# A change to a kernel

A Trainium2 kernel in Tile. Each change is traced through the code before it is run; then its result is given, and at the end why.

## The inputs

From the reference program:

~~~python
D_MODEL = 1024
BATCH = 1
SEQ = 256
DEPTH = 1
MIX_DIM = D_MODEL
HEAD_DIM = 64
ATTN_DIM = MIX_DIM // 2
N_ATTN_HEADS = ATTN_DIM // HEAD_DIM
POOL_DIM = MIX_DIM - ATTN_DIM
POOL_WINDOWS = (2, 4, 8, 16)
N_POOL_GROUPS = len(POOL_WINDOWS)
POOL_GROUP_DIM = POOL_DIM // N_POOL_GROUPS
Q_BLOCK = 128
IN_DIM = POOL_DIM + 3 * ATTN_DIM + N_ATTN_HEADS
N_EXPERT_GROUPS = 4
EXPERTS_PER_GROUP = 8
TOP_K = 2
D_EXPERT = D_MODEL // 2
PLE_DIM = 256
EPS = 1e-6
kernel_name = "hybrid_pool_fox_hmoe_ple"
_drawn_inputs = setup_inputs
def setup_inputs(seed: int = 0) -> dict:
    key = jax.random.key(seed)
    ks = jax.random.split(key, 24)
    L, D, H = DEPTH, D_MODEL, N_ATTN_HEADS
    G, E, F = N_EXPERT_GROUPS, EXPERTS_PER_GROUP, D_EXPERT
    nrm = lambda k, shape, fan_in: jax.random.normal(k, shape, jnp.float32) * (fan_in ** -0.5)
    gain = lambda k, shape: 1.0 + 0.02 * jax.random.normal(k, shape, jnp.float32)
    return {
        "x": jax.random.normal(ks[0], (BATCH, SEQ, D), jnp.float32),
        "p": jax.random.normal(ks[1], (L, BATCH, SEQ, PLE_DIM), jnp.float32),
        "g_mix": gain(ks[2], (L, D)),
        "w_in": nrm(ks[3], (L, D, IN_DIM), D),
        "b_f": jnp.linspace(1.0, 4.0, H, dtype=jnp.float32)[None, :] + 0.1 * jax.random.normal(ks[4], (L, H), jnp.float32),
        "w_pool": nrm(ks[5], (L, N_POOL_GROUPS, POOL_GROUP_DIM, POOL_GROUP_DIM), POOL_GROUP_DIM),
        "s_pool": gain(ks[6], (L, POOL_DIM)),
        "w_out": nrm(ks[7], (L, MIX_DIM, D), MIX_DIM),
        "g_ffn": gain(ks[8], (L, D)),
        "w_grp": nrm(ks[9], (L, D, G), D),
        "b_grp": 0.01 * jax.random.normal(ks[10], (L, G), jnp.float32),
        "w_rt": nrm(ks[11], (L, D, G * E), D),
        "b_rt": 0.01 * jax.random.normal(ks[12], (L, G * E), jnp.float32),
        "w_e_gate": nrm(ks[13], (L, G, E, D, F), D),
        "w_e_up": nrm(ks[14], (L, G, E, D, F), D),
        "w_e_down": nrm(ks[15], (L, G, E, F, D), F),
        "g_ple": gain(ks[16], (L, D)),
        "w_ple_gate": nrm(ks[17], (L, D, D), D),
        "w_ple_proj": nrm(ks[18], (L, PLE_DIM, D), PLE_DIM),
        "g_final": gain(ks[19], (D,)),
    }
def setup_inputs(seed=0):
    import zlib
    import numpy as np
    out = dict(_drawn_inputs(seed))
    spreads = {}
    factors = {'s_pool': 2.706,
     'b_grp': 8.0,
     'b_rt': 17.559,
     'g_ple': 64.0,
     'g_final': 8.009,
     'g_ffn': 3.869}
    for name, (base, spread) in spreads.items():
        noise = np.random.default_rng([zlib.crc32(name.encode()), seed]).standard_normal(out[name].shape)
        drawn = base * np.exp(spread * noise) if base else spread * noise
        out[name] = __import__('jax').numpy.asarray(drawn.astype(out[name].dtype))
    for name, factor in factors.items():
        out[name] = (out[name] * factor).astype(out[name].dtype)
    return out
~~~

## The kernel

This version passes the check below. Parts that the changes do not touch are left out, as marked.

~~~python
from contextlib import ExitStack
import concourse.bass as bass
import concourse.tile as tile
from concourse import mybir
from concourse.masks import make_identity
from concourse._compat import with_exitstack
F32 = mybir.dt.float32
F32R = mybir.dt.float32r
BF = mybir.dt.bfloat16
I32 = mybir.dt.int32
U32 = mybir.dt.uint32
AF = mybir.ActivationFunctionType
ALU = mybir.AluOpType
AX = mybir.AxisListType
PSUM = bass.MemoryType.PSUM
NEG = -1.0e30
EPS = 1e-6
WINDOWS = (2, 4, 8, 16)
@with_exitstack
def layer_kernel(ctx, tc, x, p, g_mix, w_in, b_f, w_pool, s_pool, w_out, g_ffn, w_grp, b_grp,
                 w_rt, b_rt, w_e_gate, w_e_up, w_e_down, g_ple, w_ple_gate, w_ple_proj, g_final, out):
    nc = tc.nc
    T, D = 256, 1024
    HD = 64
    NE, CAP = 32, 32
    const = ctx.enter_context(tc.tile_pool(name="const", bufs=1))
    big = ctx.enter_context(tc.tile_pool(name="big", bufs=1))
    wk = ctx.enter_context(tc.tile_pool(name="wk", bufs=1))
    st = ctx.enter_context(tc.tile_pool(name="st", bufs=1))
    psA = ctx.enter_context(tc.tile_pool(name="psA", bufs=2, space=PSUM))
    psB = ctx.enter_context(tc.tile_pool(name="psB", bufs=4, space=PSUM))
    def acc(name):
        return psA.tile([128, 512], F32, tag="acc", name=name)
    def tb_(name):
        return psA.tile([128, 512], F32, tag="t", name=name)
    def bankB(name):
        return psB.tile([128, 512], F32, tag="b", name=name)
    def region(i, name, dt=F32):
        return big.tile([128, 2048], dt, tag=f"R{i}", name=name)
    def halves(ids, name, rows):
        ts = [big.tile([128, 1024], F32, tag=f"R{i}", name=f"{name}{z}")
              .rearrange("p (k c) -> p k c", k=rows // 2) for z, i in enumerate(ids)]
        return ts, lambda r: ts[r // (rows // 2)][:, r % (rows // 2), :]
    def quarter(i, name, dt=F32):
        return big.tile([128, 1024], dt, tag=f"Q{i}", name=name)
    X = big.tile([128, 2, D], F32, tag="X", name="X")
    x_v = x[0].rearrange("(b p) d -> p b d", p=128)
    win_v = w_in[0].rearrange("(p k) c -> p k c", k=8)
    def by_cols(i, name, c0):
        ws = []
        for ch in range(2):
            w = region(i + ch, f"{name}{ch}").rearrange("p (k c) -> p k c", k=8)
            nc.sync.dma_start(w, win_v[:, :, c0 + 256 * ch:c0 + 256 * ch + 256])
            ws.append(w)
        return ws
    w_v = [t for kh in range(2) for t in halves((f"{8 + kh}a", f"{8 + kh}b"), f"w_v{kh}", 4)[0]]
    def load_v(k2):
        nc.sync.dma_start(w_v[k2], win_v[:, 2 * k2:2 * k2 + 2, 1536:2048])
    gm = const.tile([128, 8], F32, name="gm")
# ... lines 60 to 69 left out
    rows = const.tile([1, 44], F32, name="rows")
# ... lines 71 to 74 left out
    BD = region(7, "BD")
# ... lines 76 to 78 left out
    gf = const.tile([128, 8], F32, name="gf")
    nc.sync.dma_start(gf, g_ffn[0].rearrange("(p k) -> p k", k=8))
    gfn = const.tile([128, 2, 4], F32, name="gfn")
    nc.sync.dma_start(gfn, g_ffn[0].rearrange("(h p k) -> p h k", h=2, k=4))
    gp = const.tile([128, 4, 2], F32, name="gp")
    nc.sync.dma_start(gp, g_ple[0].rearrange("(q p k) -> p q k", q=4, k=2))
    wr = const.tile([128, 2, 4, 36], F32, name="wr")
# ... lines 86 to 94 left out
    ident = const.tile([128, 128], F32, name="ident")
    make_identity(nc, ident)
    ones = const.tile([128, 128], F32, name="ones")
    nc.gpsimd.memset(ones, 1.0)
    def rsqrt_steps(dst, sa, sb, name):
        t = st.tile([128, 3], F32, tag="rs", bufs=3, name=name)
# ... lines 101 to 119 left out
    def run(*steps):
        steps = list(steps)
        while steps:
            steps = [g for g in steps if next(g, run) is not run]
    def rsqrt(*args):
        run(rsqrt_steps(*args))
    def sumsq(dst, src, name):
        junk = wk.tile([128, src.shape[1]], BF, tag="b", bufs=2, name=name)
        return nc.scalar.activation(junk, src, AF.Square, scale=D ** -0.5, accum_out=dst)
    def split(dst, src, parts=1):
        a = src.shape[1] if len(src.shape) == 3 else 1
        hi, lo = (dst[:, z * 1024:(z + 1) * 1024].rearrange("p (a b) -> p a b", a=a) for z in range(2))
        if a == 1:
            hi, lo = hi[:, 0, :], lo[:, 0, :]
        for i in range(parts):
            n = src.shape[1] // parts
            r = slice(i * n, (i + 1) * n)
            nc.scalar.copy(hi[:, r], src[:, r])
            nc.vector.tensor_tensor(lo[:, r], src[:, r], hi[:, r].bitcast(F32), op=ALU.subtract)
        return hi, lo
# ... lines 140 to 142 left out
    POOL_ORDER = (3, 2, 1, 0)
# ... lines 144 to 150 left out
    def split_upto(n):
        while nsplit[0] < min(n, len(pieces)):
            i = nsplit[0]
            nm, src = pieces[i]
            ready[nm] = split(region(2 + i % 3, "sp_" + nm, F32R), src, 2 if i == 0 else 1)
            nsplit[0] += 1
    ident_bf = const.tile([128, 128], BF, tag="bf0", name="ident_bf")
    nc.gpsimd.tensor_copy(ident_bf, ident)
    triu = const.tile([128, 128], F32, name="triu")
    nc.gpsimd.affine_select(triu, ones, pattern=[[1, 128]], compare_op=ALU.is_ge, fill=0.0,
                            base=0, channel_multiplier=-1)
    negm = const.tile([128, 128], BF, tag="bf1", name="negm")
# ... lines 163 to 166 left out
    rsel = const.tile([128, 4], F32, name="rsel")
    for s in range(4):
        nc.vector.tensor_reduce(rsel[:, s:s + 1], id4[:, :, s, :], axis=AX.XY, op=ALU.add)
    rone = const.tile([128, 1], F32, name="rone")
    nc.vector.tensor_add(rone, rsel[:, 1:2], rsel[:, 3:4])
    hsel = const.tile([128, 2, 4], F32, name="hsel")
    hone = const.tile([128, 2], F32, name="hone")
# ... lines 174 to 178 left out
    iou = const.tile([128, 32], U32, name="iou")
    nc.gpsimd.iota(iou, pattern=[[1, 32]], base=0, channel_multiplier=0)
    slot1 = const.tile([128, 32], F32, name="slot1")
    nc.gpsimd.iota(slot1, pattern=[[1, 32]], base=1, channel_multiplier=0,
                   allow_small_or_imprecise_dtypes=True)
    grev = const.tile([128, 4], F32, name="grev")
# ... lines 185 to 187 left out
    ramp = const.tile([128, 4, 16], F32, name="ramp")
# ... lines 189 to 195 left out
    in_order = ExitStack()
    in_order.enter_context(tc.manual_schedule(engines={mybir.EngineType.PE, mybir.EngineType.DVE,
                                                       mybir.EngineType.Activation}))
    aTh = region(0, "aTh", F32R).rearrange("p (k t) -> p k t", k=8)
    aTl = region(1, "aTl", F32R).rearrange("p (k t) -> p k t", k=8)
    def x_transposes(tb, kh):
        pt = (tb_ if kh else acc)(f"at{tb}{kh}")
        for k4 in range(4):
            nc.tensor.transpose(pt[:, k4 * 128:(k4 + 1) * 128], X[:, tb, 4 * kh + k4::8], ident)
        return pt.rearrange("p (k t) -> p k t", k=4), wk.tile([128, 4, 128], F32, tag="a", bufs=3, name=f"a32{tb}{kh}")
    def x_gain(ats, tb, kh):
        pt, a32 = ats[tb, kh]
        nc.vector.tensor_tensor(a32, pt, gm[:, 4 * kh:4 * kh + 4, None].to_broadcast([128, 4, 128]), op=ALU.mult)
    def x_split(ats, tb, kh, eng=nc.vector):
        r = (slice(None), slice(4 * kh, 4 * kh + 4), slice(tb * 128, (tb + 1) * 128))
        nc.scalar.copy(aTh[r], ats[tb, kh][1])
        eng.tensor_tensor(aTl[r], ats[tb, kh][1], aTh[r].bitcast(F32), op=ALU.subtract)
    def mm3(o, l, r, first, last):
        for i, (a, b) in enumerate(((l[0], r[0]), (l[0], r[1]), (l[1], r[0]))):
            nc.tensor.matmul(o, lhsT=a, rhs=b, start=first and i == 0, stop=last and i == 2)
    ps_v = [bankB(f"ps_v{tb}") for tb in range(2)]
    def v_step(k2, tb):
        wh, wl = ready[f"v{k2}"]
        ts = slice(tb * 128, (tb + 1) * 128)
        for kk in range(2):
            k = 2 * k2 + kk
            mm3(ps_v[tb], (aTh[:, k, ts], aTl[:, k, ts]), (wh[:, kk, :], wl[:, kk, :]), k == 0, k == 7)
# ... lines 223 to 241 left out
    r1 = const.tile([128, 2], F32, name="r1")
    ss1 = st.tile([128, 2], F32, name="ss1")
# ... lines 244 to 256 left out
    V = big.tile([128, 1024], F32, tag="R5a", name="V").rearrange("p (b c) -> p b c", b=2)
    U = big.tile([128, 1024], F32, tag="R5b", name="U").rearrange("p (m t) -> p m t", m=4)
    for tb in range(2):
        nc.scalar.activation(V[:, tb, :], ps_v[tb], AF.Copy, scale=r1[:, tb:tb + 1])
    psf = tb_("ps_f")
    for k in range(8):
        for i, a in enumerate((aTh, aTl)):
            nc.tensor.matmul(psf[0:16, :T], lhsT=wfs[:, k].rearrange("p z c -> p (z c)"), rhs=a[:, k, :],
                             start=k == 0 and i == 0, stop=k == 7 and i == 1)
    psb = tb_("ps_b")
    nc.tensor.matmul(psb[:, :44], lhsT=ones[0:1, :], rhs=rows, start=True, stop=True)
    split_upto(6)
    dg = wk.tile([128, 2, 128], F32, tag="k", bufs=3, name="dg")
    for tb in range(2):
        nc.vector.tensor_scalar(dg[:, tb, :], ident, r1[:, tb:tb + 1], None, op0=ALU.mult)
    fT = wk.tile([16, T], F32, tag="k", bufs=3, name="fT")
    nc.vector.tensor_copy(fT, psf[0:16, :T])
    bB = const.tile([128, 44], F32, name="bB")
    nc.vector.tensor_copy(bB, psb[:, :44])
    QK = region(6, "QK").rearrange("p (z m t) -> p z m t", z=2, m=4)
    qT, kT = QK[:, 0], QK[:, 1]
    def feature_block(nm, m):
        ps = bankB(f"ps_{nm}{m}")
        wh, wl = ready[f"{nm}{m}"]
        for k in range(8):
            mm3(ps[:, :T], (wh[:, k, :], wl[:, k, :]), (aTh[:, k, :], aTl[:, k, :]), k == 0, k == 7)
        split_upto(nsplit[0] + 1)
        return ps
    def evacuate(ps, dst, m, scl=1.0):
        nc.vector.scalar_tensor_tensor(dst[:, m, :], ps[:, :T], scl, rB, op0=ALU.mult, op1=ALU.mult)
    cTh = [quarter(z, f"cTh{z}", F32R).rearrange("p (m t) -> p m t", m=4) for z in range(2)]
    cTl = [quarter(2, "cTl0", F32R).rearrange("p (m t) -> p m t", m=4)]
    def pool_group(g):
        u, src = U[:, g, :], U[:, g, :]
        for lv in range(g + 1):
            n = 1 << lv
            dst = BD[:, 512 + 256 * (lv % 2):768 + 256 * (lv % 2)]
            nc.gpsimd.tensor_copy(dst[:, 0:n], src[:, 0:n])
            nc.gpsimd.tensor_tensor(dst[:, n:T], src[:, n:T], src[:, 0:T - n], op=ALU.add)
            src = dst
        nc.gpsimd.tensor_tensor(src[:, 0:16], src[:, 0:16], ramp[:, g, :], op=ALU.mult)
        nc.gpsimd.tensor_scalar(src, src, 1.0 / WINDOWS[g], None, op0=ALU.mult)
        nc.gpsimd.tensor_tensor(u, src, u, op=ALU.subtract)
    def pool_map(g):
        ps = bankB(f"ps_y{g}")
        nc.tensor.matmul(ps[:, :T], lhsT=wpl[:, g, :], rhs=U[:, g, :], start=True, stop=True)
        nc.scalar.activation(cTh[0][:, g, :], ps[:, :T], AF.Copy, scale=sp[:, g:g + 1])
        nc.vector.scalar_tensor_tensor(cTl[0][:, g, :], ps[:, :T], sp[:, g:g + 1],
                                       cTh[0][:, g, :].bitcast(F32), op0=ALU.mult, op1=ALU.subtract)
    ps = [feature_block("u", POOL_ORDER[i]) for i in range(2)]
    pss = tb_("ps_s")
    nc.tensor.transpose(pss[:, 0:4], sprow, ident[0:4, 0:4])
    psr = tb_("ps_r")
    for tb in range(2):
        nc.tensor.matmul(psr[:, tb * 128:(tb + 1) * 128], lhsT=ones, rhs=dg[:, tb, :], start=True, stop=True)
    rB = wk.tile([128, T], F32, tag="k", bufs=3, name="rB")
    nc.vector.tensor_copy(rB, psr[:, :T])
    sp = const.tile([128, 4], F32, name="sp")
# ... lines 315 to 318 left out
    LF = wk.tile([128, 2, 4, 32], F32, tag="k", bufs=3, name="LF")
    nc.gpsimd.memset(LF, 0.0)
    warm = st.tile([1, 1], F32, name="warm")
    psz = tb_("ps_z")
    for tb in range(2):
        for z in range(2):
            nc.tensor.matmul(psz[:, tb * 8:tb * 8 + 8], lhsT=fT[:, tb * 128:(tb + 1) * 128],
                             rhs=ident[0:16, 8 * z:8 * z + 8], start=z == 0, stop=z == 1)
    fz = st.tile([128, 2, 8], F32, name="fz")
    for tb in range(2):
        nc.vector.scalar_tensor_tensor(fz[:, tb, :], psz[:, tb * 8:tb * 8 + 8], r1[:, tb:tb + 1],
                                       bB[:, 0:8], op0=ALU.mult, op1=ALU.add)
    fe = st.tile([128, 2, 8], F32, name="fe")
    nc.vector.scalar_tensor_tensor(fe, fz, -1.0, fz, op0=ALU.mult, op1=ALU.min)
    fm = st.tile([128, 2, 8], F32, name="fm")
# ... lines 334 to 349 left out
    evacuate(ps, qT, 0, HD ** -0.5)
    psc = tb_("ps_c")
    LFm = LF.rearrange("p b r j -> p b (r j)")
    nc.tensor.matmul(psc[:, 0:128], lhsT=LFm[:, 0, :], rhs=triu, start=True, stop=True)
    nc.tensor.matmul(psc[:, 128:256], lhsT=LFm[:, 0, :], rhs=ones, start=True, stop=False)
    nc.tensor.matmul(psc[:, 128:256], lhsT=LFm[:, 1, :], rhs=triu, start=False, stop=True)
    chi = wk.tile([128, T], F32R, tag="k", bufs=3, name="chi")
# ... lines 357 to 360 left out
    def bias_rows(name, tag, hi, lo, one):
        c = wk.tile([128, T], F32R, tag=tag, name=name)
        nc.vector.tensor_scalar(cpart, clo, lo, one, op0=ALU.mult, op1=ALU.add)
        nc.vector.scalar_tensor_tensor(c, chi, hi, cpart, op0=ALU.mult, op1=ALU.add)
        return c
# ... lines 366 to 373 left out
    def scores(hp):
        S = [acc(f"S{2 * hp + s}") for s in range(2)]
        for c0, n, q0 in ((0, 128, 0), (128, 256, 128)):
# ... lines 377 to 389 left out
        for s in range(2):
            nmx = st.tile([128, 2], F32, tag="nmx", bufs=4, name=f"nmx{2 * hp + s}")
# ... lines 392 to 394 left out
        for s in range(2):
            Pm = wk.tile([128, 384], F32, tag="a", bufs=3, name=f"P{2 * hp + s}")
            rsum = st.tile([128, 2], F32, tag="rsum", bufs=4, name=f"rsum{2 * hp + s}")
# ... lines 398 to 403 left out
        for s in range(2):
            Pm = Ps[s]
            rinv = st.tile([128, 2], F32, tag="rinv", bufs=4, name=f"rinv{2 * hp + s}")
# ... lines 407 to 410 left out
    def p_transposes(hp, Ps):
        pts = []
        for s in range(2):
            pt = tb_(f"pt{2 * hp + s}")
            for b in range(3):
                nc.tensor.transpose(pt[:, b * 128:(b + 1) * 128], Ps[s][:, b * 128:(b + 1) * 128], ident)
            PT = wk.tile([128, 384], F32, tag="b", bufs=2, name=f"PT{2 * hp + s}")
            nc.scalar.copy(PT, pt[:, :384])
            pts.append(PT)
        return pts
    def values(hp, pts):
        if hp == 0:
            cTl.append(big.tile([128, 1024], F32R, tag="R5b", name="cTl1").rearrange("p (m t) -> p m t", m=4))
        po = tb_(f"pv{hp}")
        for c0, ps_, first, last in ((0, (0, 0), True, True), (128, (0, 1), True, False),
                                     (128, (1, 2), False, True)):
# ... lines 427 to 434 left out
    def out_proj(m, tbs=(0, 1), dhs=(0, 1)):
        if not po:
            po.extend(bankB(f"po{i}") for i in range(4))
        wh, wl = ready[f"o{m}"]
        for tb in tbs:
            ts = slice(tb * 128, (tb + 1) * 128)
            l = (cTh[m // 4][:, m % 4, ts], cTl[m // 4][:, m % 4, ts])
            for dh in dhs:
                ds = slice(dh * 512, (dh + 1) * 512)
                mm3(po[2 * tb + dh], l, (wh[:, ds], wl[:, ds]), m == 0, m == 7)
        if m < 5:
            split_upto(nsplit[0] + 1)
# ... lines 447 to 453 left out
    PT_ = p_transposes(0, Ps)
    for hp in range(1, 4):
# ... lines 456 to 458 left out
        PT_ = p_transposes(hp, Ps)
# ... lines 460 to 466 left out
    ones_bf = const.tile([128, 128], BF, tag="bf0", name="ones_bf")
    nc.gpsimd.tensor_copy(ones_bf, ones)
    triu_bf = const.tile([128, 128], BF, tag="bf1", name="triu_bf")
    nc.gpsimd.tensor_copy(triu_bf, triu)
    ss2 = st.tile([128, 2, 2], F32, name="ss2")
    r2 = const.tile([128, 2], F32, name="r2")
    L = st.tile([128, 2, 36], F32, name="L")
    gmx = st.tile([128, 2], F32, name="gmx")
    goh = st.tile([128, 2, 4], F32, name="goh")
    gfi = st.tile([128, 2], F32, name="gfi")
    ML = st.tile([128, 2, 32], F32, name="ML")
    tv = st.tile([128, 2, 8], F32, name="tv")
    ti = st.tile([128, 2, 8], U32, name="ti")
    oh = st.tile([128, 2, 2, 32], BF, name="oh")
    sel = st.tile([128, 2, 32], F32, name="sel")
    pm = ML
    oq0 = wk.tile([128, 2, 128], F32, tag="c0", name="oq0")
    orr0 = wk.tile([128, 2, 128], F32, tag="c1", name="or0")
    selr = st.tile([128, 4], F32, name="selr")
    tTs, psls, pcss, g0 = {}, {}, {}, {}
    def chunk(tb, dh, k):
        return X[:, tb, dh * 512 + k:(dh + 1) * 512:4]
    def add_mixed(tb, dh, eng=nc.vector):
        xs = X[:, tb, dh * 512:(dh + 1) * 512]
        eng.tensor_tensor(xs, xs, po[2 * tb + dh], op=ALU.add)
    def square_half(tb, dh):
        sumsq(ss2[:, tb, dh:dh + 1], X[:, tb, dh * 512:(dh + 1) * 512], f"sq2{tb}{dh}")
    def half_transposes(tb, dh):
        pt = tb_(f"tt{tb}{dh}")
        for k in range(4):
            nc.tensor.transpose(pt[:, k * 128:(k + 1) * 128], chunk(tb, dh, k), ident)
        if dh == 0:
            tTs[tb] = quarter(0, f"tT{tb}").rearrange("p (h k t) -> p h k t", h=2, k=4)
        nc.scalar.copy(tTs[tb][:, dh], pt.rearrange("p (k t) -> p k t", k=4))
    def half_logits(tb, dh):
        if dh == 0:
            psls[tb] = acc(f"ps_l{tb}")
        for k in range(4):
            nc.tensor.matmul(psls[tb][:, 0:36], lhsT=tTs[tb][:, dh, k, :], rhs=wr[:, dh, k, :],
                             start=dh == 0 and k == 0, stop=dh == 1 and k == 3)
    def norm2(tb):
        return rsqrt_steps(r2[:, tb:tb + 1], ss2[:, tb, 0:1], ss2[:, tb, 1:2], f"r2{tb}")
    def choose_group(tb):
        t1 = slice(tb, tb + 1)
        nc.vector.scalar_tensor_tensor(L[:, tb, :], psls[tb][:, 0:36], r2[:, t1], bB[:, 8:44],
                                       op0=ALU.mult, op1=ALU.add)
        nc.vector.tensor_reduce(gmx[:, t1], L[:, tb, 0:4], axis=AX.X, op=ALU.max)
        nc.vector.scalar_tensor_tensor(goh[:, tb, :], L[:, tb, 0:4], gmx[:, t1], grev,
                                       op0=ALU.is_equal, op1=ALU.mult)
        nc.vector.tensor_reduce(gfi[:, t1], goh[:, tb, :], axis=AX.X, op=ALU.max)
        nc.vector.scalar_tensor_tensor(ML[:, tb, :].rearrange("p (g e) -> p g e", g=4),
                                       goh[:, tb, :, None].to_broadcast([128, 4, 8]), gfi[:, t1],
                                       L[:, tb, 4:36].rearrange("p (g e) -> p g e", g=4),
                                       op0=ALU.subtract, op1=ALU.add)
    def choose_experts(tb):
        nc.vector.max(tv[:, tb, :], ML[:, tb, :])
        nc.vector.max_index(ti[:, tb, :], tv[:, tb, :], ML[:, tb, :])
        nc.vector.tensor_tensor(oh[:, tb], ti[:, tb, 0:2, None].to_broadcast([128, 2, 32]),
                                iou[:, None, :].to_broadcast([128, 2, 32]), op=ALU.is_equal)
    def slots(dst, tb, e0, n):
        nc.vector.tensor_tensor(dst.rearrange("p (e s) -> p e s", e=n),
                                pm[:, tb, e0:e0 + n, None].to_broadcast([128, n, 32]),
                                slot1[:, None, :].to_broadcast([128, n, 32]), op=ALU.is_equal)
    def count(tb):
        pcs = pcss[tb] = acc(f"ps_cs{tb}")
        parts = [(triu_bf, tb)] + ([(ones_bf, 0)] if tb else [])
        for n, (l, b) in enumerate(parts):
            for j in range(2):
                nc.tensor.matmul(pcs[:, 0:32], lhsT=l, rhs=oh[:, b, j, :], start=n == 0 and j == 0,
                                 stop=n == len(parts) - 1 and j == 1)
    def first_slots(tb):
        e4 = lambda t: t.rearrange("p (e s) -> p e s", e=4)
        nc.vector.tensor_add(sel[:, tb, :], oh[:, tb, 0, :], oh[:, tb, 1, :])
        yield
        nc.vector.tensor_scalar(selr, sel[:, tb, 0:4], r2[:, tb:tb + 1], None, op0=ALU.mult)
        yield
        nc.vector.tensor_tensor(e4(oq0[:, tb, :]), pcss[tb][:, 0:4, None].to_broadcast([128, 4, 32]),
                                slot1[:, None, :].to_broadcast([128, 4, 32]), op=ALU.is_equal)
        yield
        nc.vector.tensor_tensor(e4(orr0[:, tb, :]), e4(oq0[:, tb, :]),
                                selr[:, :, None].to_broadcast([128, 4, 32]), op=ALU.mult)
    def all_slots(tb):
        nc.vector.tensor_tensor(pm[:, tb, :], pcss[tb][:, 0:32], sel[:, tb, :], op=ALU.mult)
        slots(oq0[:, tb, :], tb, 0, 4)
    def first_gather(tb, ks):
        for k in ks:
            if k not in g0:
                g0[k] = tb_(f"g0{k}") if k in (4, 5) else bankB(f"g0{k}")
            nc.tensor.matmul(g0[k][:, 0:128], lhsT=X[:, tb, k::8], rhs=orr0[:, tb, :],
                             start=tb == 0, stop=tb == 1)
    def first_gain(ks):
        for k in ks:
            if k % 2:
                nc.scalar.activation(xgs[0][:, k, :], g0[k][:, 0:128], AF.Copy, scale=gf[:, k:k + 1])
            else:
                nc.vector.tensor_scalar(xgs[0][:, k, :], g0[k][:, 0:128], gf[:, k:k + 1], None, op0=ALU.mult)
    def out_half(tb, dh, ms):
        for m in ms:
            out_proj(m, (tb,), (dh,))
# ... lines 566 to 591 left out
    run(norm2(1), first_slots(0))
    first_gather(0, range(6))
    choose_group(1)
    choose_experts(1)
    count(1)
    run(first_slots(1))
    first_gather(1, range(4))
    xgs, sws = {}, {}
    xgs[0] = quarter(0, "xg0").rearrange("p (k s) -> p k s", k=8)
    first_gain(range(4))
    for tb in range(2):
        all_slots(tb)
    ngm = st.tile([128, 2], F32, name="ngm")
    nc.gpsimd.tensor_scalar(ngm, gmx, -1.0, None, op0=ALU.mult)
    gex = st.tile([128, 2, 4], F32, name="gex")
    gsum = st.tile([128, 2], F32, name="gsum")
    for tb in range(2):
        nc.scalar.activation(gex[:, tb, :], L[:, tb, 0:4], AF.Exp, bias=ngm[:, tb:tb + 1],
                             accum_out=gsum[:, tb:tb + 1])
    dv = st.tile([128, 2], F32, name="dv")
    nc.gpsimd.tensor_tensor(dv, tv[:, :, 1], tv[:, :, 0], op=ALU.subtract)
    nc.scalar.activation(dv, dv, AF.Exp)
    nc.scalar.activation(warm, dv[0:1, 0:1], AF.Silu)
    comb = st.tile([128, 2, 32], F32, name="comb")
    combf = st.tile([128, 2, 32], F32, name="combf")
    ovi = st.tile([1, 1], I32, name="ovi")
    def combine_weights():
        gw = st.tile([128, 2], F32, name="gw")
        nc.vector.reciprocal(gw, gsum)
        w1 = st.tile([128, 2], F32, name="w1")
        nc.vector.tensor_scalar(w1, dv, 1.0, None, op0=ALU.add)
        nc.vector.reciprocal(w1, w1)
        nc.vector.tensor_mul(w1, w1, gw)
        w2 = st.tile([128, 2], F32, name="w2")
        nc.vector.tensor_mul(w2, w1, dv)
        nc.vector.tensor_tensor(comb, oh[:, :, 0, :], w1[:, :, None].to_broadcast([128, 2, 32]), op=ALU.mult)
        nc.vector.tensor_tensor(combf, oh[:, :, 1, :], w2[:, :, None].to_broadcast([128, 2, 32]), op=ALU.mult)
        nc.vector.tensor_add(comb, comb, combf)
    def check_capacity():
        pct = acc("ps_ct")
        for n in range(4):
            nc.tensor.matmul(pct[:, 0:32], lhsT=ones_bf, rhs=oh[:, n // 2, n % 2, :], start=n == 0, stop=n == 3)
        cmx = st.tile([128, 1], F32, name="cmx")
        nc.vector.tensor_reduce(cmx, pct[:, 0:32], axis=AX.X, op=ALU.max)
        fit = st.tile([128, 1], F32, name="fit")
        nc.vector.tensor_scalar(fit, cmx, float(CAP), None, op0=ALU.is_le)
        nc.vector.tensor_scalar(ovi, cmx[0:1, :], float(CAP), None, op0=ALU.is_gt)
        nc.vector.tensor_scalar(combf, comb, fit, None, op0=ALU.mult)
    wg_v = w_e_gate[0].rearrange("g e (p k) f -> (g e) p k f", k=8)
    wu_v = w_e_up[0].rearrange("g e (p k) f -> (g e) p k f", k=8)
    wd_v = w_e_down[0].rearrange("g e (c p) d -> (g e) p c d", p=128)
    queue = [("8a", "8b"), ("9a", "9b"), 10, 11, 12, 13, 14, 15, 0, 1, 7, 16, 17, 6, 18, 19, 2, 3, 4, ("5a", "5b")]
    def stream(name, src):
        i = queue.pop(0)
        rows = src.shape[1]
        if isinstance(i, tuple):
            ts, row = halves(i, name, rows)
            for z, t in enumerate(ts):
                nc.sync.dma_start(t, src[:, z * rows // 2:(z + 1) * rows // 2, :])
            return i, row
        w = region(i, name).rearrange("p (k c) -> p k c", k=rows)
        nc.sync.dma_start(w, src)
        return i, lambda r: w[:, r, :]
    def whole_region():
        return queue.pop(next(n for n, i in enumerate(queue) if not isinstance(i, tuple)))
    first = [None, None]
    def load_first(z):
        t = quarter(3 - z, f"w_first{z}").rearrange("p (k f) -> p k f", k=2)
        nc.sync.dma_start(t, wg_v[0, :, 2 * z:2 * z + 2, :])
        first[z] = t
    def load_last():
# ... lines 663 to 673 left out
        return gu, dn
    def load_pair(pi):
        if pi == NE // 2 - 1:
            return load_last()
        es = (2 * pi, 2 * pi + 1)
        gu, dn, used = {}, {}, []
        for kh in range(2):
            for nm, v in (("g", wg_v), ("u", wu_v)):
                for j, e in enumerate(es):
                    if (nm, e, kh) == ("g", 0, 0):
                        load_first(0)
                        gu[nm, j, kh] = lambda r: first[r // 2][:, r % 2, :]
                        continue
                    i, gu[nm, j, kh] = stream(f"w{nm}{e}{kh}", v[e, :, 4 * kh:4 * kh + 4, :])
                    used.append(i)
                    if (nm, e, kh) == ("u", 3, 0):
                        load_first(1)
        for ch in range(2):
            for j, e in enumerate(es):
                i, dn[j, ch] = stream(f"wd{e}{ch}", wd_v[e, :, 2 * ch:2 * ch + 2, :])
                used.append(i)
        if pi == 0:
            used[0:2] = [("8a", "9a"), ("8b", "9b")]
        queue.extend(used)
        return gu, dn
    def one_hots(q):
        oq = wk.tile([128, 2, 128], F32, tag="c0", name=f"oq{q}")
        orr = wk.tile([128, 2, 128], F32, tag="c1", name=f"or{q}")
        for tb in range(2):
            slots(oq[:, tb, :], tb, 4 * q, 4)
            nc.vector.tensor_scalar(orr[:, tb, :], oq[:, tb, :], r2[:, tb:tb + 1], None, op0=ALU.mult)
        return oq, orr
    def gather(q, kh, orr):
        if q not in xgs:
            t = quarter((0, 2)[q % 2], f"xg{q}") if q <= ZQ + 1 else late_rows[:, (q % 2) * 1024:(q % 2 + 1) * 1024]
            xgs[q] = t.rearrange("p (k s) -> p k s", k=8)
        xg = xgs[q]
        pg = tb_(f"pgx{q}{kh}")
        for k4 in range(4):
            for tb in range(2):
                nc.tensor.matmul(pg[:, k4 * 128:(k4 + 1) * 128], lhsT=X[:, tb, 4 * kh + k4::8],
                                 rhs=orr[:, tb, :], start=tb == 0, stop=tb == 1)
        nc.vector.tensor_tensor(xg[:, 4 * kh:4 * kh + 4, :], pg.rearrange("p (k t) -> p k t", k=4),
                                gf[:, 4 * kh:4 * kh + 4, None].to_broadcast([128, 4, 128]), op=ALU.mult)
    def scatter_weights(q, oq):
        oc = wk.tile([128, 2, 128], F32, tag="c2", name=f"oc{q}")
        for tb in range(2):
            nc.vector.tensor_tensor(oc[:, tb, :].rearrange("p (e s) -> p e s", e=4),
                                    oq[:, tb, :].rearrange("p (e s) -> p e s", e=4),
                                    combf[:, tb, 4 * q:4 * q + 4, None].to_broadcast([128, 4, 32]), op=ALU.mult)
        pw = tb_(f"sw{q}p")
        for tb in range(2):
            nc.tensor.transpose(pw[:, tb * 128:(tb + 1) * 128], oc[:, tb, :], ident)
        sw = wk.tile([128, 2, 128], F32, tag="k", bufs=3, name=f"sw{q}")
        nc.scalar.copy(sw, pw[:, :256].rearrange("p (b t) -> p b t", b=2))
        sws[q] = sw
    pair_w = load_pair(0)
    def gate_up(pi, kh, gu, pg):
        xg = xgs[pi // 2]
        for k in range(4 * kh, 4 * kh + 4):
            for c in range(4):
                j = c % 2
                sl = 64 * (pi % 2) + 32 * j
                nc.tensor.matmul(pg[32 * c:32 * c + 32, :], lhsT=xg[:, k, sl:sl + 32],
                                 rhs=gu["gu"[c // 2], j, kh](k % 4), start=k == 0, stop=k == 7,
                                 tile_position=(0, 32 * c))
    def hidden(pi, pg):
        act = wk.tile([128, 512], F32, tag="a", bufs=3, name=f"act{pi}")
        nc.scalar.activation(act[64:128, :], pg[0:64, :], AF.Silu)
        nc.vector.tensor_mul(act[64:128, :], act[64:128, :], pg[64:128, :])
        return act
    def hidden_transposes(pi, act):
        pa = tb_(f"pa{pi}")
        for c in range(4):
            nc.tensor.transpose(pa[:, c * 64:(c + 1) * 64], act[64:128, c * 128:(c + 1) * 128],
                                ident[64:128, 64:128])
        at = wk.tile([128, 4, 64], F32, tag="b", bufs=2, name=f"at{pi}")
        nc.vector.tensor_copy(at, pa[:, :256].rearrange("p (c s) -> p c s", c=4))
        return at
    def down(pi, act, dn):
        at = hidden_transposes(pi, act)
        pd = acc(f"pd{pi}")
        for c in range(4):
            for gI in range(4):
                j, dh = gI % 2, gI // 2
                nc.tensor.matmul(pd[32 * gI:32 * gI + 32, :], lhsT=at[:, c, 32 * j:32 * j + 32],
                                 rhs=dn[j, c // 2](c % 2)[:, dh * 512:(dh + 1) * 512],
                                 start=c == 0, stop=c == 3, tile_position=(0, 32 * gI))
        return pd
    def stack(pi, pd, ys):
        rs = slice(64 * (pi % 2), 64 * (pi % 2) + 64)
        nc.scalar.copy(ys[rs, 0:512], pd[0:64, :])
        nc.vector.tensor_copy(ys[rs, 512:1024], pd[64:128, :])
    def add_to_x(tb, dh, ps):
        xs = X[:, tb, dh * 512:(dh + 1) * 512]
        nc.vector.tensor_add(xs, xs, ps)
    Y = [bankB(f"Y{i}") for i in range(4)]
    ZQ = 4
    def scatter(q, ys):
        for i in range(4):
            nc.tensor.matmul(Y[i], lhsT=sws[q][:, i // 2, :], rhs=ys[:, (i % 2) * 512:(i % 2 + 1) * 512],
                             start=q == 0, stop=q == ZQ)
    def load_embedding():
        p_in = wk.tile([128, 2, 256], F32, tag="b", bufs=2, name="p_in")
        nc.sync.dma_start(p_in, p[0, 0].rearrange("(b p) e -> p b e", p=128))
        i, wpp = stream("wpp", w_ple_proj[0].rearrange("(k p) c -> p k c", p=128))
        queue.append(i)
        return p_in, wpp
    def embedding(p_in, wpp):
        psp = tb_("ps_p")
        for k in range(2):
            for tb in range(2):
                nc.tensor.transpose(psp[:, k * 256 + tb * 128:k * 256 + (tb + 1) * 128],
                                    p_in[:, tb, k * 128:(k + 1) * 128], ident)
        pT = wk.tile([128, 2, T], F32, tag="a", bufs=3, name="pT")
        nc.vector.tensor_copy(pT, psp.rearrange("p (k t) -> p k t", k=2))
        for i in range(4):
            ps = tb_(f"pp{i}")
            for k in range(2):
                nc.tensor.matmul(ps, lhsT=pT[:, k, (i // 2) * 128:(i // 2 + 1) * 128],
                                 rhs=wpp(k)[:, (i % 2) * 512:(i % 2 + 1) * 512], start=k == 0, stop=k == 1)
            nc.scalar.copy(PP[:, i // 2, (i % 2) * 512:(i % 2 + 1) * 512], ps)
    def load_gate():
        v = w_ple_gate[0].rearrange("(q p k) c -> q p k c", q=4, k=2)
        return [stream(f"wpg{i}", v[i])[1] for i in range(4)]
    ys = None
    for pi in range(2 * ZQ + 2):
        q, pr = pi // 2, pi % 2
        gu, dn = pair_w
        if pi == 2:
            PP = region(whole_region(), "PP").rearrange("p (b d) -> p b d", b=2)
            emb = load_embedding()
        if pi == 2 * ZQ + 1:
            wpg = load_gate()
            r_ht = whole_region()
            late_rows = region(whole_region(), "late_rows")
        pair_w = load_pair(pi + 1)
        pg = acc(f"pg{pi}")
        gate_up(pi, 0, gu, pg)
        if pi == 0:
            first_gather(1, (4, 5))
            for k in (6, 7):
                for tb in range(2):
                    first_gather(tb, (k,))
            combine_weights()
            first_gain(range(4, 8))
            check_capacity()
        elif pr == 0:
            scatter(q - 1, ys)
        if pr == 0:
            ys = quarter(1, f"ys{q}")
        gate_up(pi, 1, gu, pg)
        act = hidden(pi, pg)
        if pi == 0:
            scatter_weights(0, oq0)
        nqs = (q + 1,) if pr == 0 else ((6, 7) if q == ZQ else ())
        if nqs:
            oq, orr = one_hots(nqs[0])
            gather(nqs[0], 0, orr)
        if pi == 3:
            embedding(*emb)
        pd = down(pi, act, dn)
        stack(pi, pd, ys)
        for n, nq in enumerate(nqs):
            if n:
                oq, orr = one_hots(nq)
                gather(nq, 0, orr)
            gather(nq, 1, orr)
            scatter_weights(nq, oq)
        if pi == 0:
            in_order.close()
    scatter(ZQ, ys)
    for i in range(4):
        add_to_x(i // 2, i % 2, Y[i])
    def dense_path():
        tD = region(r_ht, "tD").rearrange("p (k t) -> p k t", k=8)
        for tb in range(2):
            for kh in range(2):
                pt = tb_(f"td{tb}{kh}")
                for k4 in range(4):
                    nc.tensor.transpose(pt[:, k4 * 128:(k4 + 1) * 128], X[:, tb, 4 * kh + k4::8], ident)
                nc.vector.tensor_copy(tD[:, 4 * kh:4 * kh + 4, tb * 128:(tb + 1) * 128],
                                      pt.rearrange("p (k t) -> p k t", k=4))
        dgd = wk.tile([128, 2, 128], F32, tag="c0", name="dgd")
        prd = tb_("prd")
        for tb in range(2):
            nc.vector.tensor_scalar(dgd[:, tb, :], ident, r2[:, tb:tb + 1], None, op0=ALU.mult)
            nc.tensor.matmul(prd[:, tb * 128:(tb + 1) * 128], lhsT=ones, rhs=dgd[:, tb, :], start=True, stop=True)
        rbd = wk.tile([128, T], F32, tag="c1", name="rbd")
# ... lines 863 to 867 left out
        with tc.For_i(0, NE, 1) as e:
            aD = [wk.tile([128, 2, T], F32, tag="b", bufs=2, name=f"aD{z}") for z in range(2)]
            for c in range(4):
                ph = [acc(f"ph{c}{j}") for j in range(2)]
                for j in range(2):
                    wgu = quarter(j, f"wgu{c}{j}").rearrange("p (k f) -> p k f", k=8)
                    nc.gpsimd.dma_start(wgu, wgu_v[j][bass.ds(e, 1), :, :, c * 128:(c + 1) * 128]
                                      .rearrange("o p k f -> p (o k) f"))
# ... lines 876 to 881 left out
            cc = st.tile([128, 2], F32, tag="cc", name="cc")
            nc.vector.tensor_copy(cc, comb[:, :, bass.ds(e, 1)].rearrange("p b o -> p (b o)"))
            for dh in range(2):
                pdd = [tb_(f"pdd{dh}{tb}") for tb in range(2)]
                for c in range(4):
                    wdc = wk.tile([128, 512], F32, tag="a", bufs=3, name=f"wdc{dh}{c}")
# ... lines 888 to 899 left out
    def chunk2(m):
        q, k = m // 2, m % 2
        return slice(256 * q + k, 256 * (q + 1), 2)
    hT = region(r_ht, "hT").rearrange("p (m t) -> p m t", m=8)
    for tb in range(2):
        for mh in range(2):
            pt = tb_(f"ht{tb}{mh}")
            for m4 in range(4):
                nc.tensor.transpose(pt[:, m4 * 128:(m4 + 1) * 128], X[:, tb, chunk2(4 * mh + m4)], ident)
# ... lines 909 to 911 left out
    Z = [bankB(f"Z{i}") for i in range(4)]
    NP, NQ = NE // 2, NE // 4
    def logits(g, tb):
        return Z[g][:, 256 * tb:256 * tb + 256]
    def z_part(g):
        for m in range(8):
            for tb in range(2):
                nc.tensor.matmul(logits(g, tb), lhsT=hT[:, m, tb * 128:(tb + 1) * 128],
                                 rhs=wpg[m // 2](m % 2)[:, 256 * g:256 * g + 256],
                                 start=m == 0 and tb == 0, stop=False)
    yTs, zls, ysl, zsl = {}, {}, {}, {}
    def half_of(pi):
        return slice(64 * (pi % 2), 64 * (pi % 2) + 64)
    def gained(pi):
        yTs[pi] = wk.tile([128, 8, 64], F32, tag="a", bufs=3, name=f"yT{pi}")
        pt = tb_(f"yt{pi}")
        rs = half_of(pi)
        for m in range(8):
            nc.tensor.transpose(pt[:, m * 64:(m + 1) * 64], ysl[pi // 2][rs, chunk2(m)], ident[rs, rs])
        nc.vector.tensor_tensor(yTs[pi], pt.rearrange("p (m s) -> p m s", m=8),
                                gpm[:, :, None].to_broadcast([128, 8, 64]), op=ALU.mult)
    def rows_out(pi, pd):
        q = pi // 2
        if pi % 2 == 0:
            ysl[q] = quarter(1, f"ys{q}")
            zsl[q] = quarter(3, f"zs{q}")
        stack(pi, pd, ysl[q])
        gained(pi)
    def z_rows(pi, ms=range(8)):
        if ms[0] == 0:
            zls[pi] = acc(f"zl{pi}")
        for m in ms:
            for dh in range(2):
                nc.tensor.matmul(zls[pi][64 * dh:64 * dh + 64, :], lhsT=yTs[pi][:, m, :],
                                 rhs=wpg[m // 2](m % 2)[:, dh * 512:(dh + 1) * 512],
                                 start=m == 0, stop=m == 7, tile_position=(0, 64 * dh))
        if ms[-1] == 7:
            stack(pi, zls[pi], zsl[pi // 2])
    def y_scatter(q, dh):
        pys = [tb_(f"y{q}{tb}{dh}") for tb in range(2)]
        for tb in range(2):
            nc.tensor.matmul(pys[tb], lhsT=sws[q][:, tb, :], rhs=ysl[q][:, dh * 512:(dh + 1) * 512],
                             start=True, stop=True)
        for tb in range(2):
            add_to_x(tb, dh, pys[tb])
    def z_scatter(q, n=128, gs=range(4)):
        for g in gs:
            for tb in range(2):
                nc.tensor.matmul(logits(g, tb), lhsT=sws[q][0:n, tb, :], rhs=zsl[q][0:n, 256 * g:256 * g + 256],
                                 start=False, stop=False)
    def y_scatters(q):
        for dh in range(2):
            y_scatter(q, dh)
    gfB, last = None, None
    def last_gain():
        nonlocal gfB, last
        gfr = quarter(0, "gfr")
        nc.gpsimd.dma_start(gfr[0:1, :], g_final.rearrange("(o d) -> o d", o=1))
        last = region(r_ht, "last")
        gfB = last[:, 0:D]
        for dh in range(2):
            ps = tb_(f"gfb{dh}")
            nc.tensor.matmul(ps, lhsT=ones[0:1, :], rhs=gfr[0:1, dh * 512:(dh + 1) * 512], start=True, stop=True)
            nc.scalar.copy(gfB[:, dh * 512:(dh + 1) * 512], ps)
    swq = sw1 = w = None
    def last_slots():
        nonlocal swq, sw1, w
        w = st.tile([128, 2], F32, name="w")
        nc.vector.tensor_reduce(w[:, 0:1], sws[NQ - 1], axis=AX.XY, op=ALU.add)
        swq = wk.tile([128, 2, 128], F32R, tag="k", bufs=3, name="swq")
        nc.vector.tensor_scalar(swq, sws[NQ - 1], 0.0, None, op0=ALU.is_gt)
        oq1 = wk.tile([128, 2, 128], F32, tag="c0", name="oq1")
        ps = tb_("sw1p")
        for tb in range(2):
            nc.vector.tensor_tensor(oq1[:, tb, :].rearrange("p (g s) -> p g s", g=4),
# ... lines 987 to 989 left out
        for tb in range(2):
            nc.tensor.matmul(ps[:, 256:257], lhsT=oq1[:, tb, :], rhs=combf[:, tb, NE - 1:NE],
                             start=tb == 0, stop=tb == 1)
        sw1 = wk.tile([128, 2, 128], F32R, tag="c1", name="sw1")
# ... lines 994 to 1002 left out
    def fill(pi, n):
        for f in todo[pi][n]:
            f()
    for pi in range(2 * ZQ + 2, NP - 1):
        gu, dn = pair_w
        pair_w = load_pair(pi + 1)
        pg = acc(f"pg{pi}")
        gate_up(pi, 0, gu, pg)
        fill(pi, 0)
        gate_up(pi, 1, gu, pg)
        act = hidden(pi, pg)
        fill(pi, 1)
        pd = down(pi, act, dn)
        rows_out(pi, pd)
        fill(pi, 2)
    ctx.enter_context(tc.manual_schedule(engines={mybir.EngineType.PE, mybir.EngineType.DVE,
                                                  mybir.EngineType.Activation}))
    pi, Q = NP - 1, NQ - 1
    gu, dn = pair_w
    ss3 = st.tile([128, 2, 2], F32, name="ss3")
    r3 = const.tile([128, 2], F32, name="r3")
    pgs, acts, ats1, zl1 = {}, {}, {}, {}
    wide, zhl = (big.tile([128, 512], dt, tag=f"R{i}", name=nm)
# ... lines 1026 to 1029 left out
    def rows_of(j):
        return slice(half_of(pi).start + 32 * j, half_of(pi).start + 32 * j + 32)
    def gate_up1(j, kh):
        if kh == 0:
            pgs[j] = acc(f"pg{pi}{j}")
        for k in range(4 * kh, 4 * kh + 4):
            for c in range(4):
                nc.tensor.matmul(pgs[j][32 * c:32 * c + 32, 0:256], lhsT=xgs[Q][:, k, rows_of(j)],
                                 rhs=gu["gu"[c // 2], j, kh](k % 4)[:, 256 * (c % 2):256 * (c % 2) + 256],
                                 start=k == 0, stop=k == 7, tile_position=(0, 32 * c))
    def hidden1(j):
        a = acts[j] = wk.tile([128, 256], F32, tag="a", bufs=3, name=f"act{pi}{j}")
        nc.scalar.activation(a[64:128, :], pgs[j][0:64, 0:256], AF.Silu)
        nc.vector.tensor_mul(a[64:128, :], a[64:128, :], pgs[j][64:128, 0:256])
    def hidden_transposes1(j):
        pa = tb_(f"pa{pi}{j}")
        for c in range(2):
            nc.tensor.transpose(pa[:, c * 64:(c + 1) * 64], acts[j][64:128, c * 128:(c + 1) * 128],
                                ident[64:128, 64:128])
        ats1[j] = wk.tile([128, 2, 64], F32, tag="b", bufs=2, name=f"at{pi}{j}")
        nc.vector.tensor_copy(ats1[j], pa[:, 0:128].rearrange("p (c s) -> p c s", c=2))
    def down1(j, dh, rhs):
        pd = acc(f"pd{pi}{j}{dh}")
        for c in range(4):
            for g in range(4):
                nc.tensor.matmul(pd[32 * g:32 * g + 32, 0:128],
                                 lhsT=ats1[j][:, c % 2, 32 * (c // 2):32 * (c // 2) + 32],
                                 rhs=rhs(c)[:, chunk2(g)], start=c == 0, stop=c == 3, tile_position=(0, 32 * g))
        nc.scalar.activation(wide[:, j, dh, :], pd[:, 0:128], AF.Copy, scale=w[:, 1:2] if j else 1.0)
    def pair_of(d, src):
        hi, lo = d
        nc.scalar.copy(hi, src)
        nc.vector.tensor_tensor(lo, src, hi.bitcast(F32), op=ALU.subtract)
    def last_rows(dh):
        for g in range(4):
            pair_of([yhl[rows_of(1), n, 4 * dh + g, :] for n in range(2)], wide[32 * g:32 * g + 32, 1, dh, :])
    def y_last(dh):
        pys = [(acc if dh and not tb else tb_)(f"yl{tb}{dh}") for tb in range(2)]
        for tb in range(2):
            for n in range(2):
                nc.tensor.matmul(pys[tb], lhsT=swq[:, tb, :], rhs=yhl[:, n, 4 * dh:4 * dh + 4, :],
                                 start=n == 0, stop=n == 1)
        return pys
    def add_last(dh, pys):
        for tb in range(2):
            xs = X[:, tb, dh * 512:(dh + 1) * 512].rearrange("p (q c k) -> p q k c", q=2, k=2)
            nc.vector.tensor_add(xs, xs, pys[tb].rearrange("p (q k c) -> p q k c", q=2, k=2))
    def gained1(j, dh):
        if pi not in yTs:
            yTs[pi] = wk.tile([128, 8, 64], F32, tag="a", bufs=3, name=f"yT{pi}")
        pt = tb_(f"yt{pi}{j}{dh}")
        nc.tensor.transpose(pt[:, 0:128], wide[:, j, dh, :], ident)
        nc.vector.tensor_tensor(yTs[pi][:, 4 * dh:4 * dh + 4, 32 * j:32 * j + 32],
                                pt[:, 0:128].rearrange("p (m s) -> p m s", m=4),
                                gpm[:, 4 * dh:4 * dh + 4, None].to_broadcast([128, 4, 32]), op=ALU.mult)
    def z_rows1(j, ms):
        if ms[0] == 0:
            zl1[j] = acc(f"zl{pi}{j}")
        for m in ms:
            for g in range(4):
                nc.tensor.matmul(zl1[j][32 * g:32 * g + 32, 0:256], lhsT=yTs[pi][:, m, 32 * j:32 * j + 32],
                                 rhs=wpg[m // 2](m % 2)[:, 256 * g:256 * g + 256],
                                 start=m == 0, stop=m == 7, tile_position=(0, 32 * g))
    def square3(tb, dh):
        sumsq(ss3[:, tb, dh:dh + 1], X[:, tb, dh * 512:(dh + 1) * 512], f"sq3{tb}{dh}")
# ... lines 1095 to 1129 left out
    gained1(1, 1)
    ys0 = y_last(0)
    last_rows(1)
    add_last(0, ys0)
    for tb in range(2):
        square3(tb, 0)
# ... lines 1136 to 1147 left out
        for tb in range(2):
# ... lines 1149 to 1153 left out
    r4 = const.tile([128, 2], F32, name="r4")
    ss4 = st.tile([128, 2, 2], F32, name="ss4")
    out_v = out[0].rearrange("(b p) d -> p b d", p=128)
    sgs = [wk.tile([128, 512], F32, tag="a", bufs=3, name=f"sg{i}") for i in range(3)] + [last[:, 1024:1536]]
    sl = [(i // 2, slice((i % 2) * 512, (i % 2 + 1) * 512)) for i in range(4)]
    def gate(i):
        tb, ds = sl[i]
        for c in range(2):
            nc.scalar.activation(sgs[i][:, 256 * c:256 * c + 256], logits(2 * (i % 2) + c, tb), AF.Sigmoid,
                                 scale=r3[:, tb:tb + 1])
    def weigh(i):
        tb, ds = sl[i]
        nc.vector.tensor_mul(sgs[i], sgs[i], PP[:, tb, ds])
    def add(i, eng=nc.vector):
        tb, ds = sl[i]
        eng.tensor_tensor(X[:, tb, ds], X[:, tb, ds], sgs[i], op=ALU.add)
    def square(i):
        tb, ds = sl[i]
        sumsq(ss4[:, tb, i % 2:i % 2 + 1], X[:, tb, ds], f"sq4{i}")
    def gain(i, eng=nc.vector):
        tb, ds = sl[i]
        eng.tensor_tensor(sgs[i], X[:, tb, ds], gfB[:, ds], op=ALU.mult)
    def store(i, eng):
        tb, ds = sl[i]
        if eng is nc.vector:
            nc.vector.tensor_scalar(sgs[i], sgs[i], r4[:, tb:tb + 1], None, op0=ALU.mult)
        else:
            nc.scalar.activation(sgs[i], sgs[i], AF.Copy, scale=r4[:, tb:tb + 1])
        (nc.sync if i % 2 else nc.scalar).dma_start(out_v[:, tb, ds], sgs[i])
    def norm4(tb):
        return rsqrt_steps(r4[:, tb:tb + 1], ss4[:, tb, 0:1], ss4[:, tb, 1:2], f"r4{tb}")
# ... lines 1185 to 1210 left out
_INS = ['x', 'p', 'g_mix', 'w_in', 'b_f', 'w_pool', 's_pool', 'w_out', 'g_ffn', 'w_grp', 'b_grp',
        'w_rt', 'b_rt', 'w_e_gate', 'w_e_up', 'w_e_down', 'g_ple', 'w_ple_gate', 'w_ple_proj', 'g_final']
_OUTS = [((1, 256, 1024), 'float32')]
def kernel(**inputs):
# ... lines 1215 to 1221 left out
    for name in _INS:
        a = _np.ascontiguousarray(inputs[name])
        arrays[f"in_{name}_dram"] = a
        args.append(nc.dram_tensor(f"in_{name}_dram", a.shape, _mybir.dt.from_np(a.dtype), kind="ExternalInput").ap())
    for i, (shape, dtype) in enumerate(_OUTS):
        dt = _mybir.dt.from_np(_np.dtype(dtype))
        args.append(nc.dram_tensor(f"out_{i}_dram", shape, dt, kind="ExternalOutput").ap())
# ... lines 1229 to 1233 left out
~~~

## The check

Each version is built for the chip and then run in the instruction-level simulator with its race detector on. The run must end, and the outputs must be finite and agree with the reference within bounds. A version can fail by a data race, a semaphore race, a deadlock, NaN or inf, wrong values, a read of memory that it has not written, or a refusal by the build. The simulator fills memory that was never written with NaN and refuses most reads of bytes that still belong to an earlier tile. Tile gives a tile its slot at its first write; tiles of one tag take their slots in the order in which the code first writes them, while other ready work may be reordered; a deadlock over slots is found when the kernel is built.

## Change 1, to the kernel above

~~~diff
--- before.py
+++ after.py
@@ -628,7 +628,7 @@
         nc.vector.tensor_tensor(combf, oh[:, :, 1, :], w2[:, :, None].to_broadcast([128, 2, 32]), op=ALU.mult)
         nc.vector.tensor_add(comb, comb, combf)
     def check_capacity():
-        pct = acc("ps_ct")
+        pct = tb_("ps_ct")
         for n in range(4):
             nc.tensor.matmul(pct[:, 0:32], lhsT=ones_bf, rhs=oh[:, n // 2, n % 2, :], start=n == 0, stop=n == 3)
         cmx = st.tile([128, 1], F32, name="cmx")
@@ -796,8 +796,34 @@
     def load_gate():
         v = w_ple_gate[0].rearrange("(q p k) c -> q p k c", q=4, k=2)
         return [stream(f"wpg{i}", v[i])[1] for i in range(4)]
-    ys = None
-    for pi in range(2 * ZQ + 2):
+    pws = [pair_w, load_pair(1)]
+    pgs0 = [acc(f"pg{pi}") for pi in range(2)]
+    gate_up(0, 0, pws[0][0], pgs0[0])
+    first_gather(1, (4, 5))
+    for k in (6, 7):
+        for tb in range(2):
+            first_gather(tb, (k,))
+    first_gain(range(4, 8))
+    gate_up(1, 0, pws[1][0], pgs0[1])
+    gate_up(0, 1, pws[0][0], pgs0[0])
+    act0 = hidden(0, pgs0[0])
+    combine_weights()
+    check_capacity()
+    gate_up(1, 1, pws[1][0], pgs0[1])
+    pair_w = load_pair(2)
+    ys = quarter(1, "ys0")
+    pd = down(0, act0, pws[0][1])
+    act1 = hidden(1, pgs0[1])
+    stack(0, pd, ys)
+    pd = down(1, act1, pws[1][1])
+    oq, orr = one_hots(1)
+    scatter_weights(0, oq0)
+    stack(1, pd, ys)
+    for kh in range(2):
+        gather(1, kh, orr)
+    scatter_weights(1, oq)
+    in_order.close()
+    for pi in range(2, 2 * ZQ + 2):
         q, pr = pi // 2, pi % 2
         gu, dn = pair_w
         if pi == 2:
@@ -810,22 +836,11 @@
         pair_w = load_pair(pi + 1)
         pg = acc(f"pg{pi}")
         gate_up(pi, 0, gu, pg)
-        if pi == 0:
-            first_gather(1, (4, 5))
-            for k in (6, 7):
-                for tb in range(2):
-                    first_gather(tb, (k,))
-            combine_weights()
-            first_gain(range(4, 8))
-            check_capacity()
-        elif pr == 0:
+        if pr == 0:
             scatter(q - 1, ys)
-        if pr == 0:
             ys = quarter(1, f"ys{q}")
         gate_up(pi, 1, gu, pg)
         act = hidden(pi, pg)
-        if pi == 0:
-            scatter_weights(0, oq0)
         nqs = (q + 1,) if pr == 0 else ((6, 7) if q == ZQ else ())
         if nqs:
             oq, orr = one_hots(nqs[0])
@@ -840,8 +855,6 @@
                 gather(nq, 0, orr)
             gather(nq, 1, orr)
             scatter_weights(nq, oq)
-        if pi == 0:
-            in_order.close()
     scatter(ZQ, ys)
     for i in range(4):
         add_to_x(i // 2, i % 2, Y[i])
~~~

### Trace

1. Hunks in order.
   - `check_capacity`: `pct` moves from PSUM tag `acc` (psA, 2 slots) to tag `t` (psA, 2 slots).
   - Before the loop: pairs 0 and 1 are unrolled and interleaved. This touches `acc` (pg0, pg1, pd0, pd1), `t` (ps_ct, pa0, pa1, sw0p, pgx10, pgx11, sw1p), psB banks for g06 and g07, `queue` regions through `load_pair(1)` and `load_pair(2)`, quarters Q0 to Q3, and wk tags `a`, `b`, `k`, `c0`, `c1`, `c2`.
   - The loop now starts at 2, and its `pi == 0` branches go, including `scatter_weights(0, oq0)` after `hidden`.
   - `in_order.close()` moves to just before the loop.

2. `pct` in tag `t`. `first_gather(0, range(6))` gave g04 and g05 the two `t` slots. Does ps_ct wait on something later? `first_gain(range(4, 8))` reads g04 and g05 and is written before `check_capacity()`, so g04's slot is free for ps_ct. pa0 then takes g05's slot, and pa1 takes ps_ct's after `cmx` and its reduce. That order closes the question.

3. `acc` slots. The earlier holders are ps_cs0 and ps_cs1, whose last readers are in `all_slots`, before this code. pg0 and pg1 take both slots. pd0 needs pg0's slot, last read by `act0 = hidden(0, pgs0[0])`, written before `down(0, ...)`. pd1 needs pg1's slot, last read by `act1 = hidden(1, pgs0[1])`, written before `down(1, ...)`. pg2 in the loop needs pd0's, read by `stack(0, pd, ys)`. `pd` is rebound to pd1 only after that stack call. No cycle here.

4. psB. g00 to g03 were emptied by `first_gain(range(4))`. g06 and g07 take two of those slots and are emptied by `first_gain(range(4, 8))`. `Y` is named earlier, but it is first written in `scatter(0, ys)` at pi = 2, so the banks are free.

5. Weights. Is `first[1]` set before `gate_up(0, 0, ...)` uses rows 2 and 3? `load_first(1)` runs at `("u", 3, 0)`, inside `load_pair(1)`, and `pws = [pair_w, load_pair(1)]` precedes the first `gate_up`. It is set.

6. Region queue.
   - Pair 0 takes 11 entries: 8 and 9 (halves), 10 for kh 0; 11, 12, 13, 14 for kh 1; 15, 0, 1, 7 for down.
   - Pair 1 takes 12: 16, 17, 6, 18, 19, 2, 3, 4, (5a, 5b), then (8a, 9a), (8b, 9b), 10. The last three are down weights and wait on pair 0's kh 0 readers, that is `gate_up(0, 0, ...)`, which comes before `down(1, ...)`.
   - Pair 2 takes 11 to 14, 15, 0, 1, 7, 16, 17, 6, 18. Their readers are `gate_up(0, 1)`, `down(0)` and pair 1's gate and up matmuls. None needs a pair 2 load.
   - PP and `load_pair(3)` follow in the old order.

7. Quarters. xg0 in Q0 gets columns 4 to 7 from `first_gain(range(4, 8))` before `gate_up(0, 1, ...)`; `gate_up(1, 0, ...)` reads only k 0 to 3. xg1 goes into Q2, held by `first[1]`, whose last reader is `gate_up(0, 0)`. ys0 in Q1 is written half by half: rows 0 to 63 by `stack(0)`, rows 64 to 127 by `stack(1)`, both before `scatter(0, ys)`.

8. wk tags `a` and `b`. act0 and act1 use `a` (3 slots), at0 and at1 use `b` (2 slots). Each earlier tile has its readers written earlier.

9. wk tags `c0` and `c1`, one slot each (pool `bufs=1`). `oq0` has tag `c0` and is written in `first_slots` and `all_slots`. The new order is `oq, orr = one_hots(1)`, then `scatter_weights(0, oq0)`. `one_hots(1)` makes `wk.tile([128, 2, 128], F32, tag="c0", name="oq1")` and first writes it with `slots(oq[:, 0, :], 0, 4, 4)`, a VectorE `tensor_tensor`. Is oq0 finished by then? `scatter_weights(0, oq0)` still reads `oq[:, tb, :]`, bound to oq0, in two VectorE multiplies into `oc0`. So the only `c0` slot is released after those two reads, and oq1's first write needs that release.

10. Could the two reads be issued ahead of oq1's write? They have no input from oq1: combf comes from `check_capacity()` and oc0 uses `c2`. A free scheduler could take them first. But `in_order` is still open: `tc.manual_schedule` covers `mybir.EngineType.DVE`, and `in_order.close()` stands after `scatter_weights(1, oq)`. VectorE therefore keeps written order, and the first `slots` op of `one_hots(1)` stands ahead of the reads it waits for. The removed code had `scatter_weights(0, oq0)` before `one_hots(nqs[0])`, which freed `c0` first. The cycle is: oq1 write, release of oq0, oc0 multiply, queue position behind the oq1 write.

11. `c1` does not add to it. orr0 is read last by `first_gather(1, (6/7,))`, written before `one_hots(1)`. Tag `k` has 3 slots; sw0 and sw1 fit once LF, chi and similar tiles have had their readers. The lines around `scores` are partly left out, but they precede all of this and are unchanged.

12. Forecast. PSUM rotation, the region queue and the quarters all close. The `c0` cycle does not depend on timing, since the two ends are fixed by one slot and by in-order VectorE. It is met while slots are allotted during the build, before any value or race could appear. The expected result is a deadlock over the `c0` slot between oq0 and oq1.

Verdict before the run: it deadlocks (chance of passing: 3 in 100).

### Result

The version deadlocked.

~~~text
DeadlockException: Deadlock detected!
Tile oq1_1559 (needed by I-1561, InstTensorTensor from kernel.py::527) is waiting for a slot of tag 'c0' of pool 'wk' (bufs=1); all of that tag's slots are held by oq0_1143.
Tile wu61_1628 (needed by I-1629, InstDMACopy from kernel.py::653) is waiting for a slot of tag 'R11' of pool 'big' (bufs=1); all of that tag's slots are held by wg40_1481.
Tile wu71_1630 (needed by I-1631, InstDMACopy from kernel.py::653) is waiting for a slot of tag 'R12' of pool 'big' (bufs=1); all of that tag's slots are held by wg50_1483.
Tile wd60_1632 (needed by I-1633, InstDMACopy from kernel.py::653) is waiting for a slot of tag 'R13' of pool 'big' (bufs=1); all of that tag's slots are held by wu40_1485.
Tile wd70_1634 (needed by I-1635, InstDMACopy from kernel.py::653) is waiting for a slot of tag 'R14' of pool 'big' (bufs=1); all of that tag's slots are held by wu50_1487.
Tile wd61_1636 (needed by I-1637, InstDMACopy from kernel.py::653) is waiting for a slot of tag 'R15' of pool 'big' (bufs=1); all of that tag's slots are held by wg41_1489.
Tile wd71_1638 (needed by I-1639, InstDMACopy from kernel.py::653) is waiting for a slot of tag 'R0' of pool 'big' (bufs=1); all of that tag's slots are held by wg51_1491.
Tile wg80_1742 (needed by I-1743, InstDMACopy from kernel.py::653) is waiting for a slot of tag 'R1' of pool 'big' (bufs=1); all of that tag's slots are held by wu41_1493.
Tile wg90_1744 (needed by I-1745, InstDMACopy from kernel.py::653) is waiting for a slot of tag 'R7' of pool 'big' (bufs=1); all of that tag's slots are held by wu51_1495.
Tile wu80_1746 (needed by I-1747, InstDMACopy from kernel.py::653) is waiting for a slot of tag 'R16' of pool 'big' (bufs=1); all of that tag's slots are held by wd40_1497.
Tile wu90_1748 (needed by I-1749, InstDMACopy from kernel.py::653) is waiting for a slot of tag 'R17' of pool 'big' (bufs=1); all of that tag's slots are held by wd50_1499.
[cut]
~~~

## Trying a fix

Step 9 of the trace, with step 10, already found this fault: `oq1_1559`, needed by I-1561 at line 527, waits for tag `c0` of pool `wk` (bufs=1), held by `oq0_1143`. The R11 to R17, R0, R1 and R7 waits follow downstream; the message is cut. The repair tried here puts oq0's readers first.

~~~diff
--- before.py
+++ after.py
@@ -817,6 +817,6 @@
     stack(0, pd, ys)
     pd = down(1, act1, pws[1][1])
+    scatter_weights(0, oq0)
     oq, orr = one_hots(1)
-    scatter_weights(0, oq0)
     stack(1, pd, ys)
     for kh in range(2):
~~~

Both multiplies that read oq0 now stand ahead of oq1's first write on VectorE, so `c0` is released without help from a later instruction. The order of tag `t` stays ps_ct, pa0, pa1, sw0p, pgx10, and every slot there is freed by an earlier reader. combf is written well before. The remaining risk is a second fault hidden behind the build stop, such as a wait in left-out lines on tags `k` or `c2`; it looks small. Chance of passing: 90 in 100.

The patched version passed the check.

The pass confirms the cause: with the two calls exchanged, no deadlock and no second fault shows. The patched version was not run on a chip. The patch cures the fault and keeps the interleaving of pairs 0 and 1. It gives up only issuing `one_hots(1)` ahead of `scatter_weights(0, oq0)` on VectorE, which one slot cannot allow. By the printed code the call could also stand earlier, anywhere after `check_capacity()`, but that was not run.

## Why change 1 failed

A tag with `bufs=1` holds one tile. Under `manual_schedule` an ordered engine keeps the written order, so the old tile's last read must be written before the new tile's first write on that engine. This rule comes from the code and the message. Before the change, the `pi == 0` branch after `hidden` called `scatter_weights(0, oq0)` ahead of `one_hots(nqs[0])`, and so finished the old tile first.

On a chip. The build stops while the instructions are being ordered, so no program exists and nothing reaches a chip.

The trace in hindsight. Steps 9 and 10 decided it, and they hold.

Recounted: pair 0 takes 7 + 4 = 11 queue entries, pairs 1 and 2 take 12 each. Carried on past PP (R19) and `wpp` (R2), the queue gives `wu61` R11, as the message prints.

The patched version passed with the same `acc`, `t`, quarter and region orders, so the doubts of steps 2 to 7 are settled for the check. Step 3's claim on the earlier `acc` holders and step 11's on tag `k` rest partly on left-out lines. That a free scheduler would avoid the cycle was not run.

To carry over. When calls are reordered inside a `manual_schedule` span, check for each tag whose slots are all held that the uses of one held tile can finish before the new tile's first write: none of them may stand behind that write on the same ordered engine, or wait for an instruction that does. With `bufs=1` that held tile is the old one; with more slots it may be any one of the tiles that hold them.
